# A change to a kernel

A Trainium2 kernel in Tile. Each change is traced through the code before it is run; then its result is given, and at the end why.

## The inputs

From the reference program:

~~~python
D_MODEL = 1024
BATCH = 1
SEQ = 256
DEPTH = 2
HEAD_DIM = 128
HEADS_PER_GROUP = 4
ATT_GROUPS = ((128, 1), (512, 4), (2048, 16))
N_GROUPS = len(ATT_GROUPS)
ATT_WIDTH = N_GROUPS * HEADS_PER_GROUP * HEAD_DIM
ATT_OUT = HEADS_PER_GROUP * HEAD_DIM
ROPE_DIM = HEAD_DIM // 4
ROPE_THETA = 500000.0
NEG_INF = -1e30
HYENA_WIDTH = D_MODEL
HYENA_ORDER = 2
SHORT_CONV = 3
FILTER_EMB = 33
FILTER_HIDDEN = 64
FILTER_INIT_SCALE = 0.05
DECAY_TARGET = 1e-2
FAST_DECAY_PCT = 0.3
SLOW_DECAY_PCT = 1.5
IN_WIDTH = 3 * ATT_WIDTH + 3 * HYENA_WIDTH
N_BRANCH = 2
D_FF = ((8 * D_MODEL // 3 + 255) // 256) * 256
RMS_EPS = 1e-6
kernel_name = "hybrid_dilated_attn_hyena_block"
_drawn_inputs = setup_inputs
def setup_inputs(seed: int = 0) -> dict:
    key = jax.random.key(seed)
    ks = jax.random.split(key, 24)
    def nrm(k, shape, scale):
        return jax.random.normal(k, shape, jnp.float32) * scale
    def gain(k):
        return 1.0 + nrm(k, (DEPTH, D_MODEL), 0.05)
    return {
        "x": nrm(ks[0], (BATCH, SEQ, D_MODEL), 1.0),
        "norm_mix_pre": gain(ks[1]),
        "norm_mix_post": gain(ks[2]),
        "norm_ffn_pre": gain(ks[3]),
        "norm_ffn_post": gain(ks[4]),
        "w_in": nrm(ks[5], (DEPTH, D_MODEL, IN_WIDTH), D_MODEL ** -0.5),
        "conv_w": nrm(ks[6], (DEPTH, SHORT_CONV, 3 * HYENA_WIDTH), SHORT_CONV ** -0.5),
        "conv_b": nrm(ks[7], (DEPTH, 3 * HYENA_WIDTH), 0.02),
        "filt_w1": nrm(ks[8], (DEPTH, FILTER_EMB, FILTER_HIDDEN), FILTER_EMB ** -0.5),
        "filt_b1": nrm(ks[9], (DEPTH, FILTER_HIDDEN), 0.02),
        "filt_freq1": 1.0 + nrm(ks[10], (DEPTH, FILTER_HIDDEN), 0.1),
        "filt_w2": nrm(ks[11], (DEPTH, FILTER_HIDDEN, FILTER_HIDDEN), FILTER_HIDDEN ** -0.5),
        "filt_b2": nrm(ks[12], (DEPTH, FILTER_HIDDEN), 0.02),
        "filt_freq2": 1.0 + nrm(ks[13], (DEPTH, FILTER_HIDDEN), 0.1),
        "filt_w3": nrm(ks[14], (DEPTH, FILTER_HIDDEN, 2 * HYENA_ORDER * HYENA_WIDTH),
                       FILTER_HIDDEN ** -0.5 * FILTER_INIT_SCALE),
        "hyena_bias": nrm(ks[15], (DEPTH, HYENA_ORDER, HYENA_WIDTH), 1.0),
        "w_o_attn": nrm(ks[16], (DEPTH, ATT_OUT, D_MODEL), ATT_OUT ** -0.5),
        "w_o_hyena": nrm(ks[17], (DEPTH, HYENA_WIDTH, D_MODEL), HYENA_WIDTH ** -0.5),
        "w_gate": nrm(ks[18], (DEPTH, D_MODEL, N_BRANCH * D_MODEL), D_MODEL ** -0.5),
        "b_gate": nrm(ks[19], (DEPTH, N_BRANCH * D_MODEL), 0.02),
        "w_out": nrm(ks[20], (DEPTH, D_MODEL, D_MODEL), D_MODEL ** -0.5),
        "w_gate_up": nrm(ks[21], (DEPTH, D_MODEL, 2 * D_FF), D_MODEL ** -0.5),
        "w_down": nrm(ks[22], (DEPTH, D_FF, D_MODEL), D_FF ** -0.5),
    }
def setup_inputs(seed=0):
    import zlib
    import numpy as np
    out = dict(_drawn_inputs(seed))
    spreads = {}
    factors = {'filt_b1': 6.18, 'filt_b2': 6.686, 'filt_freq2': 2.792, 'b_gate': 5.531}
    for name, (base, spread) in spreads.items():
        noise = np.random.default_rng([zlib.crc32(name.encode()), seed]).standard_normal(out[name].shape)
        drawn = base * np.exp(spread * noise) if base else spread * noise
        out[name] = __import__('jax').numpy.asarray(drawn.astype(out[name].dtype))
    for name, factor in factors.items():
        out[name] = (out[name] * factor).astype(out[name].dtype)
    return out
~~~

## The kernel

This version passes the check below.

~~~python
import math
import numpy as np
import concourse.bass as bass
from concourse import mybir
from concourse.masks import make_identity
F32 = mybir.dt.float32
F32R = mybir.dt.float32r
BF16 = mybir.dt.bfloat16
AF = mybir.ActivationFunctionType
OP = mybir.AluOpType
PSUM = bass.MemoryType.PSUM
P = 128
D = 1024
L = 256
DEPTH = 2
KT = D // P
D_FF = 2816
NF = D_FF // P
SCALE = 128 ** -0.5
EPS = 1e-6
MAGIC = 1.5 * 2.0 ** 23
POOL_LO = 5
PC_H, PC_G, PC_OH, PC_OA, PC_OUT, PC_GU, PC_DN = 0, 24, 40, 48, 52, 60, 104
N_PIECES = 126
def trunk(tc, nc, a, out):
    import contextlib
    from collections import deque
    es = contextlib.ExitStack()
    with es:
        es.enter_context(tc.manual_schedule(engines={mybir.EngineType.PE}))
        pool = lambda name, bufs=1, **kw: es.enter_context(tc.tile_pool(name=name, bufs=bufs, **kw))
        cst = pool("cst")
        wp = pool("wp")
        big = pool("big")
        sm = pool("sm")
        ps = pool("ps", space=PSUM)
        def acc():
            return ps.tile([P, 512], F32, tag="ps", bufs=8, name="acc")
        pst = psm = acc
        def bigt(dt=F32, name="big"):
            return big.tile([P, 1024], dt, tag="big", bufs=17, name=name)
        def t512(name):
            return sm.tile([P, 512], F32, tag="t512", bufs=8, name=name)
        def r512(name):
            return sm.tile([P, 512], F32R, tag="r512", bufs=8, name=name)
        def f256(name, dt=F32):
            return sm.tile([P, L], dt, tag="f256", bufs=4, name=name)
        def s1(name):
            return sm.tile([P, 1], F32, tag="s1", bufs=12, name=name)
        def mm(o, lT, r, start, stop):
            nc.tensor.matmul(o, lT, r, start=start, stop=stop)
        def mm3(o, lh, ll, rh, rl, start, stop):
            mm(o, lh, rh, start, False)
            mm(o, lh, rl, False, False)
            mm(o, ll, rh, False, stop)
        def hi_of(o, i):
            nc.scalar.activation(o, i, AF.Copy)
        def lo_of(o, i, h, eng=None):
            (eng or nc.vector).tensor_tensor(o, i, h, op=OP.subtract)
        vtt = nc.vector.tensor_tensor
        ptt = nc.gpsimd.tensor_tensor
        stt = nc.vector.scalar_tensor_tensor
        active, queue = [], deque()
        def tick(most=2):
            while queue and len(active) < most:
                active.append(queue.popleft())
            for g in list(active):
                if next(g, "end") == "end":
                    active.remove(g)
        def drain():
            while active or queue:
                tick()
        TAIL = 6
        START = 6
        def order():
            for l in range(DEPTH):
                for p in range(24):
                    yield a["wq"][l, p], 768, "big" if p in (2, 4) else "wp"
                for p in range(PC_H, PC_OH):
                    yield a["wa"][l, p], 1024, "wp"
                for p in range(24, 48):
                    yield a["wq"][l, p], 768, "wp"
                for p in range(PC_OH, N_PIECES):
                    k = p - PC_OUT
                    w = "big" if 2 <= k < 5 or (l == 1 and 16 <= p - PC_DN < 19) else "wp"
                    yield a["wa"][l, p], 1024, w
        source = order()
        ready = deque()
        count = [0]
        def prefetch():
            nxt = next(source, None)
            if nxt is None:
                return
            src, n, where = nxt
            raw = wp.tile([P, 1024], F32, tag="raw", bufs=3, name="raw")
            nc.sync.dma_start(raw[:, :n], src)
            if where == "big":
                h, lo = bigt(F32R, name="whi"), bigt(F32R, name="wlo")
            else:
                h = wp.tile([P, 1024], F32R, tag="hi", bufs=5, name="whi")
                lo = wp.tile([P, 1024], F32R, tag="lo", bufs=5, name="wlo")
            hi_of(h[:, :n], raw[:, :n])
            count[0] += 1
            lo_of(lo[:, :n], raw[:, :n], h[:, :n], nc.gpsimd if POOL_LO and count[0] % POOL_LO == 0 else None)
            ready.append((h, lo))
        def piece():
            while len(ready) < 3:
                n = len(ready)
                prefetch()
                if len(ready) == n:
                    break
            return ready.popleft()
        X = [cst.tile([P, D], F32, name=f"X{i}") for i in range(2)]
        for i in range(2):
            nc.sync.dma_start(X[i], a["x"][i * P:(i + 1) * P, :])
        ident = cst.tile([P, P], F32, name="ident")
        make_identity(nc, ident)
        mh = cst.tile([P, 1], F32, name="mh")
        nc.vector.memset(mh, -0.5)
        rope = cst.tile([P, 2, 2, 96], F32, name="rope")
        mask = cst.tile([P, 2, 512], F32, name="mask")
        cw = cst.tile([P, DEPTH, 24, 4], F32, name="cw")
        bgt = cst.tile([P, DEPTH, 16], F32, name="bgt")
        fpar = cst.tile([P, DEPTH, 4], F32, name="fpar")
        fw1 = cst.tile([33, DEPTH, 64], F32, name="fw1")
        fw2 = cst.tile([64, DEPTH, P], F32, name="fw2")
        zT = cst.tile([33, L], F32, name="zT")
        dft_h = cst.tile([P, 4, P], F32R, name="dft_h")
        dft_l = cst.tile([P, 4, P], F32R, name="dft_l")
        inv = cst.tile([P, 4, P], F32, name="inv")
        gst = [cst.tile([P, 2, P], F32R, name=f"gst{l}") for l in range(DEPTH)]
        def load_filter_consts():
            nc.sync.dma_start(zT, a["zT"])
            nc.sync.dma_start(fw1, a["fw1"])
            nc.sync.dma_start(fw2, a["fw2"])
            nc.sync.dma_start(fpar, a["fpar"])
            nc.sync.dma_start(bgt, a["bg"])
        def load_consts():
            nc.sync.dma_start(cw, a["cw"])
            nc.sync.dma_start(inv, a["dft"][:, 512:1024].rearrange("p (a b) -> p a b", a=4))
            t = t512("dftraw")
            nc.sync.dma_start(t, a["dft"][:, 0:512])
            hv, lv = (x[:, :, :].rearrange("p a b -> p (a b)") for x in (dft_h, dft_l))
            hi_of(hv, t)
            lo_of(lv, t, hv)
            nc.sync.dma_start(rope, a["rope"])
            nc.sync.dma_start(mask, a["mask"])
        def sine(o, pre, n, par, c0):
            arg = f256("arg")[:n]
            nc.vector.tensor_scalar(arg, pre, par[:n, c0:c0 + 1], par[:n, c0 + 1:c0 + 2], op0=OP.add, op1=OP.mult)
            k = f256("kk")[:n]
            nc.vector.tensor_scalar(k, arg, 1.0 / (2 * math.pi), MAGIC, op0=OP.mult, op1=OP.add)
            nc.vector.tensor_scalar(k, k, MAGIC, None, op0=OP.subtract)
            c1 = 6.28125
            c2 = math.floor((2 * math.pi - c1) * 2 ** 21) / 2 ** 21
            c3 = 2 * math.pi - c1 - c2
            for c in (c1, c2, c3):
                stt(arg, k, -c, arg, op0=OP.mult, op1=OP.add)
            nc.vector.tensor_scalar(arg, arg, math.pi, -math.pi, op0=OP.min, op1=OP.max)
            nc.scalar.activation(o, arg, AF.Sin)
        def filter_mlp(l):
            p1 = psm()
            mm(p1[:64, :L], fw1[:, l, :], zT, True, True)
            h1 = f256("h1")[:64]
            sine(h1, p1[:64, :L], 64, fpar[:, l, :], 0)
            yield
            yield
            yield
            p2 = psm()
            mm(p2[:, :L], fw2[:, l, :], h1, True, True)
            g = f256("g")
            sine(g, p2[:, :L], P, fpar[:, l, :], 2)
            gh = f256("gh", F32R)
            hi_of(gh, g)
            gv = gst[l][:, :, :].rearrange("p a b -> p (a b)")
            hi_of(gv[0:64], g[0:64])
            lo_of(gv[64:128], g[64:128], gh[64:128])
            yield
            yield
        def new_filter(l):
            K = [[[bigt(name=f"K{v}{j}{h}") for h in range(2)] for j in range(2)] for v in range(2)]
            fd = bigt(F32R, name="fd")
            def consts():
                t = t512("dftraw")
                nc.sync.dma_start(t, a["dft"][:, 1024:1536])
                hi_of(fd[:, 0:512], t)
                lo_of(fd[:, 512:1024], t, fd[:, 0:512])
                return
                yield
            return K, [consts()] + [filter_chunk(l, v, cc, K, fd) for cc in range(4) for v in range(2)]
        def filter_chunk(l, v, cc, K, fd):
            w = t512("w3")
            nc.sync.dma_start(w, a["w3"][l, v, cc])
            dec = sm.tile([P, 2, 256], F32, tag="dec", bufs=1, name="dec")
            nc.sync.dma_start(dec, a["dec"][cc])
            bb = sm.tile([P, 256], F32, tag="bb", bufs=1, name="bb")
            nc.sync.dma_start(bb, a["hyb"][l, v, cc * 256:(cc + 1) * 256].partition_broadcast(P))
            sd = t512("sd")
            ptt(sd[:, 0:256], w[:, 0:256], w[:, 256:512], op=OP.add)
            ptt(sd[:, 256:512], w[:, 0:256], w[:, 256:512], op=OP.subtract)
            sh, sl = r512("sh"), r512("sl")
            hi_of(sh, sd)
            lo_of(sl[:64], sd[:64], sh[:64], nc.gpsimd)
            yield
            yield
            Dh, Dl = [], []
            for e in range(2):
                h = psm()
                mm(h, gst[l][:, e, :], sh, True, False)
                mm(h, gst[l][0:64, e, :], sl[0:64], False, True)
                d = t512("dd")
                for q in range(2):
                    vtt(d[:, q * 256:(q + 1) * 256], h[:, q * 256:(q + 1) * 256], dec[:, e, :], op=OP.mult)
                dh, dl = r512("dh"), r512("dl")
                hi_of(dh, d)
                lo_of(dl, d, dh)
                Dh.append(dh)
                Dl.append(dl)
            yield
            yield
            hh, cq = cc // 2, cc % 2
            for s in range(2):
                z = psm()
                for e in range(2):
                    b = (2 * s + e) * P
                    mm3(z[:, e * 256:(e + 1) * 256], fd[:, b:b + P], fd[:, 512 + b:512 + b + P],
                        Dh[e][:, s * 256:(s + 1) * 256], Dl[e][:, s * 256:(s + 1) * 256], True, True)
                ev = f256("ev")
                if s == 0:
                    vtt(ev, z[:, 0:256], bb, op=OP.add)
                else:
                    nc.scalar.activation(ev, z[:, 0:256], AF.Copy)
                k0 = K[v][0][hh][:, cq * 512 + s * 256: cq * 512 + s * 256 + 256]
                k1 = K[v][1][hh][:, cq * 512 + s * 256: cq * 512 + s * 256 + 256]
                vtt(k0, z[:, 256:512], ev, op=OP.add)
                if s == 0:
                    vtt(k1, ev, z[:, 256:512], op=OP.subtract)
                else:
                    vtt(k1, z[:, 256:512], ev, op=OP.subtract)
            yield
        def gain(l, n):
            g = bigt(name="gain")
            nc.sync.dma_start(g, a["gains"][l, n].partition_broadcast(P))
            return g
        def rstd_of(halves):
            ss = sm.tile([P, 2], F32, tag="s2", bufs=4, name="ss")
            for h in range(2):
                jk = sm.tile([P, 512], BF16, tag="junk", bufs=1, name="jk")
                nc.scalar.activation(jk, halves[h], AF.Square, accum_out=ss[:, h:h + 1])
            v = s1("nv")
            ptt(v, ss[:, 0:1], ss[:, 1:2], op=OP.add)
            nc.gpsimd.tensor_scalar(v, v, 1.0 / D, EPS, op0=OP.mult, op1=OP.add)
            r = s1("nr")
            ptt(r, v, mh, op=OP.pow)
            return r
        HALF = [slice(0, 512), slice(512, 1024)]
        def post_norm(i, g, banks):
            with tc.high_priority():
                t = [t512("pn") for h in range(2)]
                for h in range(2):
                    vtt(t[h], banks[h], g[:, HALF[h]], op=OP.mult)
                r = rstd_of(banks)
                for h in range(2):
                    stt(X[i][:, HALF[h]], t[h], r, X[i][:, HALF[h]], op0=OP.mult, op1=OP.add)
        def pre_norm(i, g):
            with tc.high_priority():
                r = rstd_of([X[i][:, s] for s in HALF])
                u = bigt(name="u")
                for s in HALF:
                    stt(u[:, s], X[i][:, s], r, g[:, s], op0=OP.mult, op1=OP.mult)
            return u
        def to_cols(i, u, U):
            UH, UL = U
            with tc.high_priority():
                for h in range(2):
                    t = pst()
                    for q in range(4):
                        nc.tensor.transpose(t[:, q * P:(q + 1) * P], u[:, h * 512 + q * P: h * 512 + (q + 1) * P],
                                            ident)
                    uh = UH[:, i, 4 * h:4 * h + 4, :].rearrange("p a b -> p (a b)")
                    ul = UL[:, i, 4 * h:4 * h + 4, :].rearrange("p a b -> p (a b)")
                    hi_of(uh, t)
                    lo_of(ul, t, uh)
        def new_U():
            return (cst.tile([P, 2, KT, P], F32R, tag="UH", name="UH"),
                    cst.tile([P, 2, KT, P], F32R, tag="UL", name="UL"))
        def col_proj(U):
            UH, UL = U
            wh, wl = piece()
            o = acc()[:, :L]
            for k in range(KT):
                s = slice(k * P, (k + 1) * P)
                mm3(o, wh[:, s], wl[:, s], UH[:, :, k, :], UL[:, :, k, :], k == 0, k == KT - 1)
            return o
        def rows_of(U, o, i, pc, kk, n):
            UH, UL = U
            for k in range(2):
                kt = 2 * kk + k
                w = slice(k * n, (k + 1) * n)
                mm3(o[:, :n], UH[:, i, kt, :], UL[:, i, kt, :], pc[0][:, w], pc[1][:, w], kt == 0, kt == KT - 1)
        def row_proj(l, n, left, mid):
            banks = [[acc() for h in range(2)] for i in range(2)]
            def part(k, i, pc, lr, hs=(0, 1)):
                for h in hs:
                    mm3(banks[i][h], lr[0][:, i * P:(i + 1) * P], lr[1][:, i * P:(i + 1) * P],
                        pc[0][:, HALF[h]], pc[1][:, HALF[h]], k == 0, k == n - 1)
            held = []
            nt = mid[0]
            for k in range(n):
                pc, lr = piece(), left(k)
                part(k, 0, pc, lr)
                if k < n - nt:
                    part(k, 1, pc, lr)
                    tick()
                else:
                    held.append((k, pc, lr))
            g, g2 = gain(l, mid[1]), gain(*mid[2]) if mid[2] else None
            post_norm(0, g, banks[0])
            us = [pre_norm(0, g2)] if g2 else None
            for h in range(2):
                for k, pc, lr in held:
                    part(k, 1, pc, lr, (h,))
            post_norm(1, g, banks[1])
            if g2:
                us.append(pre_norm(1, g2))
            return us
        def ct(T, c, n=1):
            return T[c // 4][:, (c % 4) * L:(c % 4 + n) * L]
        def fold(z):
            f = z.rearrange("p c (r a) -> p c r a", r=4)[:, :, :, 0:32]
            b = z[:, :, ::-1].rearrange("p c (r a) -> p c r a", r=4)[:, :, :, 0:32]
            return f, b
        def conv(v, cc, z, xg, K):
            f, b = fold(z)
            eo = sm.tile([P, 2, 2, P], F32, tag="t512", bufs=8, name="eo")
            ptt(eo[:, 0].rearrange("p c (r a) -> p c r a", r=4), f, b, op=OP.add)
            ptt(eo[:, 1].rearrange("p c (r a) -> p c r a", r=4), f, b, op=OP.subtract)
            yield
            yield
            t = pst()
            for q in range(4):
                nc.tensor.transpose(t[:, q * P:(q + 1) * P], eo[:, q // 2, q % 2, :], ident)
            nh, nl = r512("nh"), r512("nl")
            hi_of(nh, t)
            lo_of(nl, t, nh)
            yield
            Y = []
            for j in range(2):
                zz = psm()
                for s in range(2):
                    mm3(zz[:, s * 256:(s + 1) * 256], dft_h[:, 2 * s + j, :], dft_l[:, 2 * s + j, :],
                        nh[:, s * 256:(s + 1) * 256], nl[:, s * 256:(s + 1) * 256], True, True)
                Kt = K[v][j][cc // 2][:, (cc % 2) * 512:(cc % 2) * 512 + 512]
                t1, t2 = t512("t1"), t512("t2")
                vtt(t1, zz, Kt, op=OP.mult)
                vtt(t2[:, 0:256], zz[:, 0:256], Kt[:, 256:512], op=OP.mult)
                vtt(t2[:, 256:512], zz[:, 256:512], Kt[:, 0:256], op=OP.mult)
                ptt(t1[:, 0:256], t1[:, 0:256], t1[:, 256:512], op=OP.subtract)
                ptt(t1[:, 256:512], t2[:, 0:256], t2[:, 256:512], op=OP.add)
                Y.append(t1)
            yield
            yield
            pq = psm()
            for c in range(2):
                for s in range(2):
                    w = slice(s * 256 + c * P, s * 256 + (c + 1) * P)
                    for j in range(2):
                        mm(pq[:, w], Y[j][:, w], inv[:, 2 * s + j, :], j == 0, j == 1)
            pe = f256("pe")
            nc.scalar.activation(pe, pq[:, 0:256], AF.Copy)
            ys = t512("ys")
            vtt(ys[:, 0:256], pq[:, 256:512], pe, op=OP.add)
            vtt(ys[:, 256:512], pe, pq[:, 256:512], op=OP.subtract)
            f, b = fold(xg)
            for q, w in enumerate((f, b)):
                ptt(w, w, ys[:, q * 256:(q + 1) * 256].rearrange("p (c r a) -> p c r a", c=2, r=4), op=OP.mult)
            yield
            yield
        def shortconv(l, y, u, c):
            w = [cw[:, l, c, q:q + 1] for q in range(4)]
            nc.scalar.activation(y, u, AF.Identity, bias=w[3], scale=w[1])
            stt(y[:, 64:256], u[:, 0:192], w[0], y[:, 64:256], op0=OP.mult, op1=OP.add)
            stt(y[:, 0:192], u[:, 64:256], w[2], y[:, 0:192], op0=OP.mult, op1=OP.add)
            stt(y[:, 1:64], u[:, 192:255], w[0], y[:, 1:64], op0=OP.mult, op1=OP.add)
            stt(y[:, 192:255], u[:, 1:64], w[2], y[:, 192:255], op0=OP.mult, op1=OP.add)
        def rotary(xq, i):
            xq = xq.rearrange("p (h d) -> p h d", d=P)
            x1, x2 = xq[:, :, 0:16], xq[:, :, 16:32]
            cs, sn = (rope[:, i, q, 0:48].rearrange("p (h d) -> p h d", d=16) for q in range(2))
            rt = sm.tile([P, 4, 48], F32, tag="rt", bufs=2, name="rt")
            v4 = [rt[:, q, :].rearrange("p (h d) -> p h d", d=16) for q in range(4)]
            ptt(v4[0], x1, cs, op=OP.mult)
            ptt(v4[1], x2, sn, op=OP.mult)
            ptt(v4[2], x2, cs, op=OP.mult)
            ptt(v4[3], x1, sn, op=OP.mult)
            ptt(x1, v4[0], v4[1], op=OP.subtract)
            ptt(x2, v4[2], v4[3], op=OP.add)
        def attend(s, qk, vt, OT):
            GG = [bigt(name="G") for _ in range(2)]
            G = [GG[0][:, 0:512], GG[0][:, 512:1024], GG[1][:, 0:512]]
            for g in range(3):
                t = pst()
                for q in range(4):
                    j, i = q // 2, q % 2
                    nc.tensor.transpose(t[:, q * P:(q + 1) * P], qk[i][:, j * 384 + g * P: j * 384 + (g + 1) * P],
                                        ident)
                if g < 2:
                    nc.scalar.activation(G[g], t, AF.Copy)
                else:
                    nc.vector.tensor_copy(G[g], t)
                if g:
                    yield
            S = bigt(name="S")
            for i in range(2):
                sp = psm()
                mm(sp[:, 0:256], G[0][:, i * P:(i + 1) * P], G[0][:, 256:512], True, True)
                for g in (1, 2):
                    mm(sp[:, P + g * P:2 * P + g * P], G[g][:, i * P:(i + 1) * P],
                       G[g][:, 256 + i * P:256 + (i + 1) * P], True, True)
                Si = S[:, HALF[i]]
                mx, nm, den, rd = s1("mx"), s1("nm"), s1("den"), s1("rd")
                nc.vector.tensor_tensor_reduce(out=Si, in0=sp, in1=mask[:, i, :], scale=1.0, scalar=-3.0e38,
                                               op0=OP.add, op1=OP.max, accum_out=mx)
                nc.gpsimd.tensor_scalar(nm, mx, -SCALE, None, op0=OP.mult)
                nc.scalar.activation(Si, Si, AF.Exp, bias=nm, scale=SCALE, accum_out=den)
                nc.vector.reciprocal(rd, den)
                nc.vector.tensor_scalar(Si, Si, rd, None, op0=OP.mult)
            yield
            yield
            yield
            PT = bigt(name="PT")
            for i in range(2):
                t = pst()
                for q in range(4):
                    nc.tensor.transpose(t[:, q * P:(q + 1) * P], S[:, i * 512 + q * P:i * 512 + (q + 1) * P], ident)
                if i:
                    nc.scalar.activation(PT[:, HALF[i]], t, AF.Copy)
                else:
                    nc.vector.tensor_copy(PT[:, HALF[i]], t)
            yield
            op = psm()
            for i in range(2):
                for b in range(4):
                    kt = b if b < 2 else i
                    g = 0 if b < 2 else b - 1
                    w = slice(kt * 384 + g * P, kt * 384 + (g + 1) * P)
                    mm(op[:, i * P:(i + 1) * P], vt[:, w], PT[:, i * 512 + b * P:i * 512 + (b + 1) * P], b == 0, b == 3)
            w = slice(s * L, (s + 1) * L)
            hi_of(OT[0][:, w], op[:, :L])
            lo_of(OT[1][:, w], op[:, :L], OT[0][:, w])
            yield
        def qkv_out(j, i, o, qk, vt):
            if j < 2:
                w = slice(j * 384, (j + 1) * 384)
                nc.scalar.activation(qk[i][:, w], o[:, :384], AF.Copy)
                rotary(qk[i][:, w], i)
            else:
                nc.scalar.activation(vt[:, i * 384:(i + 1) * 384], o[:, :384], AF.Copy)
        def mixer(l, us, K):
            U = new_U()
            qk = [bigt(name="qk") for i in range(2)]
            o = [[acc() for i in range(2)] for j in range(2)]
            pcs = []
            to_cols(0, us[0], U)
            for n in range(START):
                pcs.append(piece())
                rows_of(U, o[n // 4][0], 0, pcs[n], n % 4, 384)
            to_cols(1, us[1], U)
            for n in range(START):
                rows_of(U, o[n // 4][1], 1, pcs[n], n % 4, 384)
            for n in range(START, 8):
                pc = piece()
                for i in range(2):
                    rows_of(U, o[n // 4][i], i, pc, n % 4, 384)
            for j in range(2):
                for i in range(2):
                    qkv_out(j, i, o[j][i], qk, None)
            OT = bigt(F32R, name="OTH"), bigt(F32R, name="OTL")
            def slot(s, qk):
                vt = bigt(name="vt")
                for j in range(3) if s else (2,):
                    o = [acc() for i in range(2)]
                    for kk in range(4):
                        pc = piece()
                        for i in range(2):
                            rows_of(U, o[i], i, pc, kk, 384)
                        if kk < 3:
                            tick()
                    for i in range(2):
                        qkv_out(j, i, o[i], qk, vt)
                    tick()
                return attend(s, qk, vt, OT)
            queue.append(slot(0, qk))
            queue.append(slot(1, [bigt(name="qk") for i in range(2)]))
            X1 = [bigt(name="X1") for h in range(2)]
            X2 = [bigt(name="X2") for h in range(2)]
            for cc in range(4):
                hv = t512("hv")
                for T, c0 in ((None, 0), (X1, 8), (X2, 16)):
                    for q in range(2):
                        c = 2 * cc + q
                        shortconv(l, ct(T, c) if T else hv[:, q * L:(q + 1) * L], col_proj(U), c0 + c)
                        tick()
                x1c, x2c = (ct(T, 2 * cc, 2).rearrange("p (c n) -> p c n", c=2) for T in (X1, X2))
                hvc = hv[:, :].rearrange("p (c n) -> p c n", c=2)
                def both(cc=cc, hvc=hvc, x1c=x1c, x2c=x2c):
                    yield from conv(0, cc, hvc, x1c, K)
                    yield from conv(1, cc, x1c, x2c, K)
                queue.append(both())
            GT = [bigt(name="GT") for h in range(4)]
            for c in range(16):
                nc.scalar.activation(ct(GT, c), col_proj(U), AF.Sigmoid, bias=bgt[:, l, c:c + 1])
                tick()
            for s in (2, 3):
                att = slot(s, [bigt(name="qk") for i in range(2)])
                if s == 2:
                    drain()
                queue.append(att)
            ZH, ZL = [], []
            for h in range(2):
                zh, zl = bigt(F32R, name="zh"), bigt(F32R, name="zl")
                hi_of(zh, X2[h])
                lo_of(zl, X2[h], zh)
                ZH.append(zh)
                ZL.append(zl)
            for c in range(8):
                wh, wl = piece()
                o = acc()
                for k in range(KT):
                    s = slice(k * P, (k + 1) * P)
                    mm3(o[:, :L], wh[:, s], wl[:, s], ct(ZH, k), ct(ZL, k), k == 0, k == KT - 1)
                vtt(ct(GT, 8 + c), ct(GT, 8 + c), o[:, :L], op=OP.mult)
                tick()
            drain()
            MH = [bigt(F32R, name="MH") for h in range(2)]
            ML = [bigt(F32R, name="ML") for h in range(2)]
            for c in range(8):
                if c % 2 == 0:
                    wh, wl = piece()
                o = acc()
                for k in range(4):
                    s = slice((c % 2) * 512 + k * P, (c % 2) * 512 + (k + 1) * P)
                    mm3(o[:, :L], wh[:, s], wl[:, s], ct([OT[0]], k), ct([OT[1]], k), k == 0, k == 3)
                g0 = ct(GT, c)
                vtt(g0, g0, o[:, :L], op=OP.mult)
                vtt(g0, g0, ct(GT, 8 + c), op=OP.add)
                hi_of(ct(MH, c), g0)
                lo_of(ct(ML, c), g0, ct(MH, c))
            return row_proj(l, KT, lambda k: (ct(MH, k), ct(ML, k)), (TAIL, 1, (l, 2)))
        def ffn(l, us):
            U = new_U()
            HF = [bigt(name="HF") for f in range(6)]
            o = [acc() for i in range(2)]
            pcs = []
            hn = t512("hn")
            for i in range(2):
                to_cols(i, us[i], U)
                for n in range(4):
                    if i == 0:
                        pcs.append(piece())
                    rows_of(U, o[i], i, pcs[n], n, 512)
                sl = f256("silu")
                nc.scalar.activation(sl, o[i][:, 0:256], AF.Silu)
                vtt(hn[:, i * 256:(i + 1) * 256], o[i][:, 256:512], sl, op=OP.mult)
            def first():
                yield
                t = pst()
                for q in range(4):
                    f, i = q // 2, q % 2
                    nc.tensor.transpose(t[:, q * P:(q + 1) * P], hn[:, i * 256 + f * P:i * 256 + (f + 1) * P], ident)
                nc.scalar.activation(HF[0][:, 0:512], t, AF.Copy)
                yield
            queue.appendleft(first())
            for f in range(2, NF):
                oa, ob = col_proj(U), col_proj(U)
                sl = f256("silu")
                nc.scalar.activation(sl, oa, AF.Silu)
                vtt(ct(HF, f), ob, sl, op=OP.mult)
                tick()
            def left(f):
                hs = r512("hs")
                hi_of(hs[:, :L], ct(HF, f))
                lo_of(hs[:, L:], ct(HF, f), hs[:, :L])
                return hs[:, :L], hs[:, L:]
            return row_proj(l, NF, left, (3, 3, (l + 1, 0)) if l + 1 < DEPTH else (TAIL, 3, None))
        g = gain(0, 0)
        for _ in range(3):
            prefetch()
        load_filter_consts()
        us = [pre_norm(i, g) for i in range(2)]
        queue.extend(filter_mlp(l) for l in range(DEPTH))
        K, jobs = new_filter(0)
        queue.extend(jobs)
        load_consts()
        for l in range(DEPTH):
            us = mixer(l, us, K)
            if l + 1 < DEPTH:
                K, jobs = new_filter(l + 1)
                queue.extend(jobs)
            us = ffn(l, us)
        for i in range(2):
            nc.sync.dma_start(out[i * P:(i + 1) * P, :], X[i])
PERM = 4 * (np.arange(L) % 64) + np.arange(L) // 64
def _tables():
    c = {}
    inv = (np.float32(500000.0) ** (-np.arange(0, 32, 2, dtype=np.float32) / np.float32(32))).astype(np.float32)
    ang = PERM.astype(np.float32)[:, None] * inv[None, :]
    rope = np.stack([np.cos(ang), np.sin(ang)], 1).astype(np.float32)
    rope = np.tile(rope, (1, 1, 6)).reshape(2, P, 2, 96).transpose(1, 0, 2, 3)
    c["rope"] = np.ascontiguousarray(rope)
    mask = np.full((P, 2, 512), -1e30, np.float32)
    for i in range(2):
        tq = PERM[i * P:(i + 1) * P][:, None]
        ok0 = np.abs(tq - PERM[None, :]) <= 64
        tk = PERM[i * P:(i + 1) * P][None, :]
        ok1 = (tq % 4 == tk % 4) & (np.abs(tq - tk) <= 256)
        ok2 = (tq % 16 == tk % 16) & (np.abs(tq - tk) <= 1024)
        mask[:, i, :][np.concatenate([ok0, ok1, ok2], 1)] = 0.0
    c["mask"] = mask
    m = np.arange(P)
    n = 4 * (m % 32) + m // 32
    freq = 2 * np.pi * (np.arange(256) + 0.5) / 512
    fr = [freq[:P], freq[255 - m]]
    blocks = []
    for fn in (np.cos, np.sin):
        for j in range(2):
            blocks.append(fn((n[:, None] - 127.5) * fr[j][None, :]))
    for fn in (np.cos, np.sin):
        for j in range(2):
            blocks.append(fn(fr[j][:, None] * (n[None, :] - 127.5)) / 256)
    for fn in (np.cos, np.sin):
        for e in range(2):
            blocks.append(fn((2 * m[:, None] + e) * freq[None, :P]))
    c["dft"] = np.concatenate(blocks, 1).astype(np.float32)
    t = np.linspace(0.0, 1.0, L, dtype=np.float32)[:, None]
    w = (2.0 * np.pi * np.arange(L, dtype=np.float32)[:, None] / L).astype(np.float32)
    f = np.linspace(1e-4, 15, 16, dtype=np.float32)[None, :]
    z = np.concatenate([t, np.cos(f * w), -np.sin(f * w)], -1).astype(np.float32)
    eo = np.concatenate([np.arange(0, L, 2), np.arange(1, L, 2)])
    c["zT"] = np.ascontiguousarray(z[eo].T)
    deltas = np.linspace(math.log(1e-2) / 1.5, math.log(1e-2) / 0.3, D, dtype=np.float32)
    dec = np.exp(-t * np.abs(deltas)[None, :]).astype(np.float32)[eo]
    c["dec"] = np.ascontiguousarray(dec.reshape(2, P, 4, 256).transpose(2, 1, 0, 3))
    return c
def _col_pieces(w):
    k, n = w.shape
    return w.reshape(k // P, P, n // P, P).transpose(2, 1, 0, 3).reshape(n // P, P, k)
def _pack(i):
    d = _tables()
    d["x"] = np.ascontiguousarray(i["x"][0][PERM])
    d["gains"] = np.stack([i["norm_mix_pre"], i["norm_mix_post"], i["norm_ffn_pre"], i["norm_ffn_post"]], 1)
    wa = np.empty((DEPTH, N_PIECES, P, 1024), np.float32)
    wq = np.empty((DEPTH, 48, P, 768), np.float32)
    for l in range(DEPTH):
        win = i["w_in"][l]
        hv, x1, x2 = (_col_pieces(win[:, 4608 + q * D:4608 + (q + 1) * D]) for q in range(3))
        for cc in range(4):
            c = slice(2 * cc, 2 * cc + 2)
            wa[l, PC_H + 6 * cc:PC_H + 6 * cc + 6] = np.concatenate([hv[c], x1[c], x2[c]])
        wa[l, PC_G:PC_G + 16] = _col_pieces(i["w_gate"][l])
        wa[l, PC_OH:PC_OH + 8] = _col_pieces(i["w_o_hyena"][l])
        wa[l, PC_OA:PC_OA + 4] = _col_pieces(i["w_o_attn"][l]).reshape(4, 2, P, 512).transpose(0, 2, 1, 3).reshape(
            4, P, 1024)
        wa[l, PC_OUT:PC_OUT + 8] = i["w_out"][l].reshape(8, P, D)
        gu = i["w_gate_up"][l].reshape(D, 2, D_FF)
        wa[l, PC_GU:PC_GU + 4] = gu[:, :, :256].reshape(4, 2, P, 512).transpose(0, 2, 1, 3).reshape(4, P, 1024)
        for q in range(2):
            wa[l, PC_GU + 4 + q:PC_GU + 44:2] = _col_pieces(gu[:, q, 256:])
        wa[l, PC_DN:PC_DN + NF] = i["w_down"][l].reshape(NF, P, D)
        q = win[:, :4608].reshape(4, 2, P, 3, 3, 4, P)
        wq[l] = q.transpose(5, 3, 0, 2, 1, 4, 6).reshape(48, P, 768)
    d["wa"], d["wq"] = wa, wq
    cwb = np.concatenate([i["conv_w"], i["conv_b"][:, None, :]], 1)
    d["cw"] = np.ascontiguousarray(cwb.reshape(DEPTH, 4, 24, P).transpose(3, 0, 2, 1))
    d["bg"] = np.ascontiguousarray(i["b_gate"].reshape(DEPTH, 16, P).transpose(2, 0, 1))
    fp = np.stack([i["filt_b1"], i["filt_freq1"], i["filt_b2"], i["filt_freq2"]], -1)
    d["fpar"] = np.ascontiguousarray(np.concatenate([fp, fp], 1).transpose(1, 0, 2))
    d["fw1"] = np.ascontiguousarray(i["filt_w1"].transpose(1, 0, 2))
    w2 = i["filt_w2"]
    d["fw2"] = np.ascontiguousarray(np.concatenate([w2, w2], 2).transpose(1, 0, 2))
    w3 = i["filt_w3"].reshape(DEPTH, 64, 2, 2, 4, 256).transpose(0, 2, 4, 1, 3, 5)
    w3 = w3.reshape(DEPTH, 2, 4, 64, 512)
    d["w3"] = np.ascontiguousarray(np.concatenate([w3, w3], 3))
    d["hyb"] = i["hyena_bias"]
    return d
_OUT_SHAPE = (L, D)
def kernel(**inputs):
    import concourse.bacc as _bacc
    import concourse.tile as _tile
    from concourse.bass_utils import run_bass_kernel_spmd as _run
    arrays = {k: np.ascontiguousarray(v) for k, v in _pack({k: np.asarray(v) for k, v in inputs.items()}).items()}
    nc = _bacc.Bacc("TRN2", target_bir_lowering=False, num_devices=1)
    feeds, aps = {}, {}
    for name, v in arrays.items():
        feeds[f"in_{name}_dram"] = v
        aps[name] = nc.dram_tensor(f"in_{name}_dram", v.shape, mybir.dt.from_np(v.dtype), kind="ExternalInput").ap()
    out = nc.dram_tensor("out_0_dram", _OUT_SHAPE, F32, kind="ExternalOutput").ap()
    with _tile.TileContext(nc, schedule_with_timeline_sim=True) as tc:
        trunk(tc, nc, aps, out)
    r = _run(nc, [feeds], core_ids=[0])
    y = r.results[0]["out_0_dram"]
    res = np.empty((1, L, D), np.float32)
    res[0, PERM] = y
    return res
~~~

## The check

Each version is built for the chip and then run in the instruction-level simulator with its race detector on. The run must end, and the outputs must be finite and agree with the reference within bounds. A version can fail by a data race, a semaphore race, a deadlock, NaN or inf, wrong values, a read of memory that it has not written, or a refusal by the build. The simulator fills memory that was never written with NaN and refuses most reads of bytes that still belong to an earlier tile. Tile gives a tile its slot at its first write; tiles of one tag take their slots in the order in which the code first writes them, while other ready work may be reordered; a deadlock over slots is found when the kernel is built.

## Change 1, to the kernel above

~~~diff
--- before.py
+++ after.py
@@ -122,9 +122,10 @@
         cw = cst.tile([P, DEPTH, 24, 4], F32, name="cw")
         bgt = cst.tile([P, DEPTH, 16], F32, name="bgt")
         fpar = cst.tile([P, DEPTH, 4], F32, name="fpar")
-        fw1 = cst.tile([33, DEPTH, 64], F32, name="fw1")
-        fw2 = cst.tile([64, DEPTH, P], F32, name="fw2")
-        zT = cst.tile([33, L], F32, name="zT")
+        fc = bigt(name="fc")
+        zT = fc[0:33, 0:256]
+        fw1 = fc[0:33, 256:384].rearrange("p (l a) -> p l a", l=DEPTH)
+        fw2 = fc[0:64, 384:640].rearrange("p (l a) -> p l a", l=DEPTH)
         dft_h = cst.tile([P, 4, P], F32R, name="dft_h")
         dft_l = cst.tile([P, 4, P], F32R, name="dft_l")
         inv = cst.tile([P, 4, P], F32, name="inv")
@@ -246,20 +247,18 @@
             ss = sm.tile([P, 2], F32, tag="s2", bufs=4, name="ss")
             for h in range(2):
                 jk = sm.tile([P, 512], BF16, tag="junk", bufs=1, name="jk")
-                nc.scalar.activation(jk, halves[h], AF.Square, accum_out=ss[:, h:h + 1])
-            v = s1("nv")
-            ptt(v, ss[:, 0:1], ss[:, 1:2], op=OP.add)
-            nc.gpsimd.tensor_scalar(v, v, 1.0 / D, EPS, op0=OP.mult, op1=OP.add)
-            r = s1("nr")
+                nc.scalar.activation(jk, halves[h], AF.Square, scale=D ** -0.5, accum_out=ss[:, h:h + 1])
+            v, r = s1("nv"), s1("nr")
+            nc.gpsimd.tensor_scalar(v, ss[:, 0:1], ss[:, 1:2], EPS, op0=OP.add, op1=OP.add)
             ptt(r, v, mh, op=OP.pow)
             return r
         HALF = [slice(0, 512), slice(512, 1024)]
         def post_norm(i, g, banks):
             with tc.high_priority():
                 t = [t512("pn") for h in range(2)]
+                r = rstd_of(banks)
                 for h in range(2):
                     vtt(t[h], banks[h], g[:, HALF[h]], op=OP.mult)
-                r = rstd_of(banks)
                 for h in range(2):
                     stt(X[i][:, HALF[h]], t[h], r, X[i][:, HALF[h]], op0=OP.mult, op1=OP.add)
         def pre_norm(i, g):
@@ -298,7 +297,7 @@
                 kt = 2 * kk + k
                 w = slice(k * n, (k + 1) * n)
                 mm3(o[:, :n], UH[:, i, kt, :], UL[:, i, kt, :], pc[0][:, w], pc[1][:, w], kt == 0, kt == KT - 1)
-        def row_proj(l, n, left, mid):
+        def row_proj(l, n, left, mid, late=()):
             banks = [[acc() for h in range(2)] for i in range(2)]
             def part(k, i, pc, lr, hs=(0, 1)):
                 for h in hs:
@@ -317,9 +316,12 @@
             g, g2 = gain(l, mid[1]), gain(*mid[2]) if mid[2] else None
             post_norm(0, g, banks[0])
             us = [pre_norm(0, g2)] if g2 else None
+            queue.extend(late)
             for h in range(2):
                 for k, pc, lr in held:
                     part(k, 1, pc, lr, (h,))
+                    if late:
+                        tick()
             post_norm(1, g, banks[1])
             if g2:
                 us.append(pre_norm(1, g2))
@@ -464,21 +466,28 @@
             to_cols(0, us[0], U)
             for n in range(START):
                 pcs.append(piece())
+                if n == START - 2:
+                    to_cols(1, us[1], U)
                 rows_of(U, o[n // 4][0], 0, pcs[n], n % 4, 384)
-            to_cols(1, us[1], U)
+                tick()
             for n in range(START):
                 rows_of(U, o[n // 4][1], 1, pcs[n], n % 4, 384)
+                tick()
             for n in range(START, 8):
                 pc = piece()
                 for i in range(2):
                     rows_of(U, o[n // 4][i], i, pc, n % 4, 384)
+                tick()
             for j in range(2):
                 for i in range(2):
                     qkv_out(j, i, o[j][i], qk, None)
             OT = bigt(F32R, name="OTH"), bigt(F32R, name="OTL")
-            def slot(s, qk):
+            def slot(s, qk, then=None):
                 vt = bigt(name="vt")
                 for j in range(3) if s else (2,):
+                    if j == 2 and then:
+                        drain()
+                        then()
                     o = [acc() for i in range(2)]
                     for kk in range(4):
                         pc = piece()
@@ -511,18 +520,19 @@
             for c in range(16):
                 nc.scalar.activation(ct(GT, c), col_proj(U), AF.Sigmoid, bias=bgt[:, l, c:c + 1])
                 tick()
+            ZH, ZL = [], []
+            def z_split():
+                for h in range(2):
+                    zh, zl = bigt(F32R, name="zh"), bigt(F32R, name="zl")
+                    hi_of(zh, X2[h])
+                    lo_of(zl, X2[h], zh)
+                    ZH.append(zh)
+                    ZL.append(zl)
             for s in (2, 3):
-                att = slot(s, [bigt(name="qk") for i in range(2)])
+                att = slot(s, [bigt(name="qk") for i in range(2)], z_split if s == 3 else None)
                 if s == 2:
                     drain()
                 queue.append(att)
-            ZH, ZL = [], []
-            for h in range(2):
-                zh, zl = bigt(F32R, name="zh"), bigt(F32R, name="zl")
-                hi_of(zh, X2[h])
-                lo_of(zl, X2[h], zh)
-                ZH.append(zh)
-                ZL.append(zl)
             for c in range(8):
                 wh, wl = piece()
                 o = acc()
@@ -547,7 +557,7 @@
                 hi_of(ct(MH, c), g0)
                 lo_of(ct(ML, c), g0, ct(MH, c))
             return row_proj(l, KT, lambda k: (ct(MH, k), ct(ML, k)), (TAIL, 1, (l, 2)))
-        def ffn(l, us):
+        def ffn(l, us, late):
             U = new_U()
             HF = [bigt(name="HF") for f in range(6)]
             o = [acc() for i in range(2)]
@@ -578,16 +588,17 @@
                 vtt(ct(HF, f), ob, sl, op=OP.mult)
                 tick()
             def left(f):
-                hs = r512("hs")
+                hs = sm.tile([P, 512], F32R, tag="hs", bufs=3, name="hs")
                 hi_of(hs[:, :L], ct(HF, f))
                 lo_of(hs[:, L:], ct(HF, f), hs[:, :L])
                 return hs[:, :L], hs[:, L:]
-            return row_proj(l, NF, left, (3, 3, (l + 1, 0)) if l + 1 < DEPTH else (TAIL, 3, None))
+            return row_proj(l, NF, left, (3, 3, (l + 1, 0)) if l + 1 < DEPTH else (TAIL, 3, None),
+                            late)
         g = gain(0, 0)
+        us = [pre_norm(i, g) for i in range(2)]
         for _ in range(3):
             prefetch()
         load_filter_consts()
-        us = [pre_norm(i, g) for i in range(2)]
         queue.extend(filter_mlp(l) for l in range(DEPTH))
         K, jobs = new_filter(0)
         queue.extend(jobs)
@@ -596,8 +607,10 @@
             us = mixer(l, us, K)
             if l + 1 < DEPTH:
                 K, jobs = new_filter(l + 1)
-                queue.extend(jobs)
-            us = ffn(l, us)
+                queue.extend(jobs[:-2])
+                jobs = jobs[-2:]
+            us = ffn(l, us, jobs)
+            jobs = []
         for i in range(2):
             nc.sync.dma_start(out[i * P:(i + 1) * P, :], X[i])
 PERM = 4 * (np.arange(L) % 64) + np.arange(L) // 64
~~~

### Trace

1. Hunks in order.
   - `zT`, `fw1`, `fw2` leave `cst` and become views of `fc`, a tile of tag "big" (17 slots).
   - `rstd_of`: `scale=D ** -0.5` inside Square, one gpsimd `tensor_scalar` with a pointer operand in place of two ops.
   - `post_norm`: `rstd_of` moves above the multiplies.
   - `row_proj`: new `late`, with ticks in the held loop.
   - `mixer` start: `to_cols(1, ...)` moves to n == 4, ticks added.
   - `slot`: new `then`; `z_split` runs inside slot 3 (four "big" tiles).
   - `ffn`: new `late`; `left` moves from tag r512 (8 slots) to a new tag hs (3 slots).
   - Startup: `pre_norm` precedes the prefetches; the last two filter jobs are passed as `late`.

2. Who writes `fc`, and do the shapes fit? `load_filter_consts` writes columns 0:256 on 33 partitions, 256:384 as [33,2,64], and 384:640 as [64,2,128]. `filter_mlp` reads exactly `fw1[:, l, :]`, `zT` and `fw2[:, l, :]`, so each byte read is written by a DMA first. The rest of `fc` is never read.

3. Does `fc` crowd tag "big" at the start? Live then: gain, two u, the hi/lo pairs of pieces 2 and 4, and `fc`, which makes 8. The 14 new ticks (6 + 6 + 2) finish both `filter_mlp` generators on tick 6, which releases `fc`. From tick 7 come `fd` and the first K tiles: 1 + 4, at most 13 even if nothing had been freed. That closes within 17.

4. Is the new norm arithmetic right? Square of x/32 summed over 1024 columns gives the mean square in two halves; `tensor_scalar(v, ss[:, 0:1], ss[:, 1:2], EPS, op0=OP.add, op1=OP.add)` forms their sum plus EPS. All operands are SBUF fp32, so GpSimd touches no PSUM, which the Trainium skill's PSUM page forbids it. The value equals the old one up to rounding.

5. `post_norm`: both `rstd_of(banks)` and the multiplies only read the PSUM banks, so swapping them changes no value. ScalarE and VectorE reading one bank stay serialized by Tile's bank tracking.

6. Mixer start: pieces 0..5 are held, of which 0, 1, 3, 5 sit in tag hi (5 slots). Popping piece 5 prefetches 6 and 7, so the hi tile of piece 7 waits for piece 0, whose last reader is `rows_of(U, o[0][1], 1, pcs[0], ...)`. What lies on PE between: `rows_of` for n = 5 and tick 6. Neither uses piece 7, so no cycle forms.

7. `z_split` in slot 3: the drain at s == 2 has ended every convolution, so X2 is final and K is dead. Live at the split: GT 4, OT 2, X2 2, qk 2, and zh/zl 4, total 14; `then` is preceded by `drain()`, so attend 2's scratch is finished. `vt` makes 15. X2 is then released, so G and S of attend 3 fit too.

8. `late` in ffn of layer 0: `nt` is 3, so the held loop gives 2 × 3 = 6 ticks; a filter chunk takes 6 `next` calls. Any remainder runs on the ticks of mixer(1), before the drains. The K tiles for cc = 3 already have slots from cc = 2. For layer 1, `jobs = []` is passed, so no tick occurs there.

9. Space. The new tag hs adds 3 × 2048 = 6144 B and the removed constants give back 512 + 1024 + 1024 = 2560 B. cst: X 8192, ident 512, mh 32, rope 1536, mask 4096, cw 768, bgt 128, fpar 32, dft_h/dft_l/inv 6144, gst 2048, UH/UL 16384: 39872. wp: 12288 + 20480 + 20480 = 53248. big: 69632. sm: t512 16384, r512 16384, f256 4096, s1 384, dec 2048, bb 1024, s2 128, junk 1024, rt 1536, hs 6144: 49152. Total 211904 B against about 212992 B (the SBUF page's roughly 208 KiB). It fits narrowly.

10. Tag hs in layer 0. `row_proj(l, NF, left, (3, 3, (1, 0)))`: n = 22, `nt` = 3. For k = 0..18 both `part(k, 0, ...)` and `part(k, 1, ...)` run at once, so each hs is released in its own trip. Trips k = 19, 20, 21 go to `held`: three hs tiles, three slots. It fits exactly.

11. Tag hs in layer 1. Here `mid` is `(TAIL, 3, None)` and `TAIL = 6`, so `nt` = 6 and `k < n - nt` means k < 16. Trips:
   - k = 0 and k = 8: both row halves run; the slot is free again.
   - k = 16, 17, 18: `held.append((k, pc, lr))`; `part(k, 1, ...)` is not issued, so three hs tiles occupy all three slots.
   - k = 19: `left(19)` calls `hi_of(hs[:, :L], ct(HF, 19))`, the first write of a fourth tile, which needs the slot of hs16.

12. When is hs16 released? Its last readers are `part(16, 1, pc, lr, (h,))` for h = 0 and 1, in the loop after `post_norm(0, g, banks[0])`. Could PE run those early? `tc.manual_schedule(engines={mybir.EngineType.PE})` keeps PE in code order, so they follow `part(19, 0, ...)`, `part(20, 0, ...)` and `part(21, 0, ...)`. `part(19, 0, ...)` reads hs19. So hs19 waits for hs16, hs16 waits for PE to pass part 19, and part 19 waits for hs19: a closed cycle.

13. Did the former tag avoid it? r512 had 8 slots, and six held tiles fitted. The held weights do not interfere: `16 <= p - PC_DN < 19` puts three pieces in "big", those of the first three of the six held trips.

14. Weighing. Steps 2 to 10 close, the narrowest being space. Step 12's cycle does not depend on timing: it follows from three slots, six held tiles and PE's fixed order, and allocation meets it while the kernel is built. The forecast is a slot deadlock on tag hs in the second layer's down projection.

Verdict before the run: it deadlocks (chance of passing: 3 in 100).

### Result

The version deadlocked.

~~~text
DeadlockException: Deadlock detected!
Tile hs_12516 (needed by I-12517, InstActivation from kernel.py::57) is waiting for a slot of tag 'hs' (without tag= or offset=, a tile's tag is its name) of pool 'sm' (bufs=3); all of that tag's slots are held by hs_12471, hs_12486, hs_12501.
If the tiles on a line above must be live at the same time, raise bufs= for their tag or give some of them another tag.
  line 711, in kernel: with _tile.TileContext(nc, schedule_with_timeline_sim=True) as tc:
~~~

## Trying a fix

Steps 11 and 12 found this fault: hs_12471, hs_12486 and hs_12501 are the held tiles of k = 16, 17, 18, filling bufs=3, and hs_12516 is that of k = 19, whose first write is activation I-12517. Layer 1 needs six slots, without 6144 B more.

~~~diff
--- before.py
+++ after.py
@@ -589,5 +589,5 @@
                 tick()
             def left(f):
-                hs = sm.tile([P, 512], F32R, tag="hs", bufs=3, name="hs")
+                hs = sm.tile([P, 512], F32R, tag="hs", bufs=3, name="hs") if late else r512("hs")
                 hi_of(hs[:, :L], ct(HF, f))
                 lo_of(hs[:, L:], ct(HF, f), hs[:, :L])
~~~

Layer 1 has an empty late, so its six held tiles go to r512: eight slots, with every filter chunk and convolution already drained. Layer 0 keeps hs for its three held tiles beside the late chunks. No slot is added, so step 9's 211904 B stand. The message came from trip 19 of the last projection, so the earlier slot waits had been met; what remains open is a race or wrong value that the deadlock hid. Chance of passing: 90 in 100.

The patched version passed the check.

The run confirms that both layers' down projections now find slots for their held tiles, and that the whole patched kernel builds and agrees with the reference in the simulator; it was not run on a chip. The patch cures the fault: r512 holds layer 1's six tiles with two slots spare. It gives up the separate tag only there, where `late` is empty. Each hunk on its own remains unproven. The try named only a race or wrong value as open; the slot waits after trip 19 were open too, and the passing build met them.

## Why change 1 failed

The rule comes from the message and the code: tiles that must be live at the same time need as many slots in their tag, and a slot waits for its tile's last reader. That reader here is a matmul that PE, kept in code order, may run only after a matmul on the waiting tile. Before the change, `hs = r512("hs")` drew on eight slots in both layers, enough for the six tiles that layer 1 holds.

On a chip. The build stops while the instructions are being ordered, so no program exists and nothing reaches a chip.

The trace in hindsight. Steps 10 to 12 decided it.

Step 3 is false in "on tick 6, which releases `fc`": the last read, `mm(p2[:, :L], fw2[:, l, :], h1, True, True)`, runs in the fourth call. Step 6 is false in "Popping piece 5 prefetches 6 and 7": with three prefetched at the start, popping piece 4 prefetches 6 and popping 5 prefetches 7. Piece 7 still waits for piece 0, so its conclusion stands.

The failing build settled nothing about values or races in the other hunks. The patched version keeps them and passed, so together they hold under the check.

To carry over. When a tile moves to a new tag with fewer slots, count for every call of the shared loop how many of its tiles are held until a later loop on an engine kept in code order, using each call's own arguments.
